# A change to a kernel

A Trainium2 kernel in Tile for eight cores. Each change is traced through the code before it is run; then its result is given, and at the end why.

## The inputs

From the reference program:

~~~python
D_MODEL = 2048
BATCH = 1
SEQ = 256
DEPTH = 1
RWKV_WIDTH = 1024
RWKV_HEAD_DIM = 64
RWKV_HEADS = RWKV_WIDTH // RWKV_HEAD_DIM
DECAY_LORA = 64
ICLR_LORA = 64
GN_EPS = 64e-5
MOBA_WIDTH = 1024
MOBA_HEAD_DIM = 64
MOBA_HEADS = MOBA_WIDTH // MOBA_HEAD_DIM
MOBA_BLOCK = 256
MOBA_TOPK = 3
QUERY_CHUNK = 16
RMS_EPS = 1e-6
NEG_INF = -1e30
IN_SPLITS = (RWKV_WIDTH, RWKV_WIDTH, RWKV_WIDTH, RWKV_WIDTH, DECAY_LORA, ICLR_LORA,
             MOBA_WIDTH, MOBA_WIDTH, MOBA_WIDTH, MOBA_WIDTH, D_MODEL, D_MODEL)
IN_COLS = 4 * RWKV_WIDTH + DECAY_LORA + ICLR_LORA + 4 * MOBA_WIDTH + 2 * D_MODEL
kernel_name = "hybrid_rwkv7_moba_gated_block"
_first_inputs = setup_float32
_narrow_inputs = setup_float32
~~~

The reference program's inputs, by name, type and shape, before any split over the cores:

~~~text
x: bfloat16 [1, 256, 2048]
norm_w: bfloat16 [1, 2048]
w_in: bfloat16 [1, 2048, 12416]
mu_r: bfloat16 [1, 1024]
mu_k: bfloat16 [1, 1024]
mu_v: bfloat16 [1, 1024]
mu_w: bfloat16 [1, 64]
mu_a: bfloat16 [1, 64]
w0: bfloat16 [1, 1024]
w_decay_up: bfloat16 [1, 64, 1024]
a0: bfloat16 [1, 1024]
w_iclr_up: bfloat16 [1, 64, 1024]
k_k: bfloat16 [1, 1024]
k_a: bfloat16 [1, 1024]
r_k: bfloat16 [1, 1024]
gn_w: bfloat16 [1, 1024]
gn_b: bfloat16 [1, 1024]
q_norm_w: bfloat16 [1, 64]
k_norm_w: bfloat16 [1, 64]
w_proj_rwkv: bfloat16 [1, 1024, 2048]
w_proj_moba: bfloat16 [1, 1024, 2048]
w_out: bfloat16 [1, 2048, 2048]
~~~

## The kernel

This version passes the check below.

~~~python
import contextlib
import numpy as np
import ml_dtypes
import concourse.bass as bass
import concourse.tile as tile
from concourse import mybir
from concourse.libnrt import (PhysicalAddress, get_dma_mask_from_physical, logical_to_physical_core_id)
ALL8 = ("core_a", "core_b", "hbm")
BF = mybir.dt.bfloat16
F32 = mybir.dt.float32
I32 = mybir.dt.int32
U16 = mybir.dt.uint16
AL = mybir.AluOpType
AF = mybir.ActivationFunctionType
AX = mybir.AxisListType
T = 256
KT = 16
CDEC = float(np.exp(-0.5))
def input_shard_spec():
    spec = {}
    for n in ("mu_r", "mu_k", "mu_v", "w0", "a0", "k_k", "k_a", "r_k", "gn_w", "gn_b"):
        spec[n] = (None, ALL8)
    for n in ("w_decay_up", "w_iclr_up", "w_proj_rwkv", "w_proj_moba", "w_out"):
        spec[n] = (None, None, ALL8)
    return spec
def _consts():
    i = np.arange(128)
    blk = (i[:, None] // 64) == (i[None, :] // 64)
    eye = np.eye(128)
    ii = i % 64
    j = np.arange(64)
    low = (j[None, :] < ii[:, None]) * 1.0
    upp = (j[None, :] > ii[:, None]) * 1.0
    c = [
        eye,
        eye - blk / 64.0,
        blk * 1.0,
        (i[:, None] < i[None, :]) * 1.0,
        (i[:, None] <= i[None, :]) * 1.0,
        (i[:, None] <= i[None, :]) * 1.0,
        low, upp, low, upp,
        np.where(i[None, :] > i[:, None], -1e30, 0.0),
        (j[None, :] == ii[:, None]) * 1.0,
        np.zeros((128, 64)),
    ]
    return np.concatenate(c, axis=1).astype(ml_dtypes.bfloat16)
def kernel(tc, ins, outs):
    nc = tc.nc
    out = outs[0]
    V, S, G, P = nc.vector, nc.scalar, nc.gpsimd, nc.tensor
    pid = nc.sync.partition_id()
    x = ins["x"][0]
    win = ins["w_in"][0].rearrange("(kt p) n -> p kt n", p=128)
    cdram = nc.inline_tensor(_consts(), name="kconsts")
    with (
        tc.sbuf_pool(name="sb", bufs=1) as sb,
        tc.sbuf_pool(name="lv", bufs=3) as lv,
        tc.psum_pool(name="ps", bufs=1) as ps,
    ):
        def st(shape, dt, name):
            return sb.tile(shape, dt, name=name)
        def pmm(shape, name, dt=F32):
            return ps.tile(shape, dt, name=name, tag="mm", bufs=2)
        def pc(shape, name, dt=F32):
            return ps.tile(shape, dt, name=name, tag="c", bufs=2)
        def pt(shape, name, dt=F32):
            return ps.tile(shape, dt, name=name, tag="t", bufs=2)
        yb_loc = st([128, T], BF, "yb_loc")
        yb_all = st([128, 8, T], BF, "yb_all")
        ya_loc = [st([128, 128], BF, f"ya_loc{h}") for h in range(2)]
        ya_all = [st([128, 8, 128], BF, f"ya_all{h}") for h in range(2)]
        m_loc = [st([128, n, 128], BF, f"m_loc{i}") for i, n in enumerate((2, 1, 1))]
        m_all = [st([128, 8, n, 128], BF, f"m_all{i}") for i, n in enumerate((2, 1, 1))]
        o_pieces = {(c, a): (st([128, n], BF, f"o_loc{c}{a}"), st([128, 8, n], BF, f"o_all{c}{a}"))
                    for c, a, n in ((0, 0, 256), (1, 0, 256))}
        shared = [yb_all, *ya_all, *m_all, *(p[1] for p in o_pieces.values())]
        for _, oa in o_pieces.values():
            V.memset(oa[:], 0.0)
        with tc.collective(
            replica_groups=[list(range(8))], shared_outs=[t[:] for t in shared], sems=8
        ) as cc:
            sem_of = dict(zip([id(t) for t in shared], cc.sems))
            def gather(dst, src, pat):
                sem = sem_of[id(dst)]
                inc = cc.remote_dma_broadcast_einops(dst[:], src[:], remote_sem=sem, repeat=pat)
                cc.wait_inc(sem, inc, acquire=[dst[:]])
            warm = st([128, 8], F32, "warm")
            V.memset(warm[:], 0.0)
            zer = st([128, 384], BF, "zer")
            V.memset(zer[:], 0.0)
            rowsA = st([16, 128], BF, "rowsA")
            rowsB = st([8, 128], BF, "rowsB")
            V.memset(rowsB[:], 0.0)
            rowsC = st([8, 128], BF, "rowsC")
            V.memset(rowsC[:], 0.0)
            xs = st([128, 2, 2048], BF, "xs")
            ident = st([128, 128], BF, "ident")
            cst = st([128, 9, 128], BF, "cst")
            cent, ones_b, causal, eye64 = cst[:, 0], cst[:, 1], cst[:, 7], cst[:, 8, 0:64]
            upper, blk64 = cst[:, 2:5].bitcast(U16), cst[:, 5:7].bitcast(U16)
            wup = st([128, 128], BF, "wup")
            early = ("w0", "a0", "mu_l", "mu_k", "k_k", "k_a")
            late = ("mu_r", "r_k", "mu_v", "gn_w", "gn_b", "q_norm_w", "k_norm_w")
            def vrow(eng, n):
                t, i = (rowsB, early.index(n)) if n in early else (rowsC, late.index(n))
                if n in ("q_norm_w", "k_norm_w"):
                    eng.dma_start(out=t[i:i + 1, :].rearrange("p (a b) -> p a b", a=2),
                                  in_=ins[n][0:1, :].unsqueeze(1).broadcast_to([1, 2, 64]))
                elif n == "mu_l":
                    eng.dma_start(out=t[i:i + 1, 0:64], in_=ins["mu_w"][0:1, :])
                    eng.dma_start(out=t[i:i + 1, 64:128], in_=ins["mu_a"][0:1, :])
                else:
                    eng.dma_start(out=t[i:i + 1, :], in_=ins[n][0:1, :])
            def wload(name, base, width, dyn=True, cut=1):
                t = st([128, KT, width], BF, name)
                for i in range(cut):
                    ks = slice(i * KT // cut, (i + 1) * KT // cut)
                    src = win[:, ks, bass.ds(pid * width + base, width)] if dyn else win[:, ks, base:base + width]
                    nc.sync.dma_start(out=t[:, ks], in_=src)
                return t
            S.dma_start(out=rowsA[:], in_=ins["norm_w"][0].rearrange("(a b) -> a b", b=128))
            S.dma_start(out=ident[:], in_=cdram[:, 0:128])
            S.activation(out=warm[:], in_=warm[:], func=AF.Exp)
            for h in range(2):
                for tt in range(2):
                    nc.sync.dma_start(out=xs[:, tt, h * 1024:(h + 1) * 1024],
                                      in_=x[tt * 128:(tt + 1) * 128, h * 1024:(h + 1) * 1024])
            vrow(S, "mu_l")
            for n in ("w0", "a0"):
                vrow(G, n)
            G.dma_start(out=wup[0:64, :], in_=ins["w_decay_up"][0])
            G.dma_start(out=wup[64:128, :], in_=ins["w_iclr_up"][0])
            w_l = st([128, KT, 128], BF, "w_l")
            for h in range(2):
                ks = slice(8 * h, 8 * h + 8)
                nc.sync.dma_start(out=w_l[:, ks], in_=win[:, ks, 4096:4224])
                for n in (("mu_k", "k_k", "k_a"), ())[h]:
                    vrow(nc.sync, n)
            w_k = wload("w_k", 1024, 128, cut=4)
            for n in ("mu_r", "r_k"):
                vrow(nc.sync, n)
            cview = cdram[:, 128:1280].rearrange("p (a b) -> p a b", b=128)
            nc.sync.dma_start(out=cst[:, 0:2], in_=cview[:, 0:2])
            w_gb = st([128, KT, 256], BF, "w_gb")
            for h in range(2):
                ks = slice(8 * h, 8 * h + 8)
                nc.sync.dma_start(out=w_gb[:, ks], in_=win[:, ks, bass.ds(pid * 256 + 10368, 256)])
                for n in (("mu_v", "gn_w"), ("gn_b",))[h]:
                    vrow(nc.sync, n)
            nc.sync.dma_start(out=cst[:, 2:9], in_=cview[:, 2:9])
            for n in ("q_norm_w", "k_norm_w"):
                vrow(nc.sync, n)
            w_r = wload("w_r", 0, 128)
            w_v = wload("w_v", 2048, 128)
            w_q = wload("w_q", 4224, 128)
            w_kq = wload("w_kq", 5248, 128)
            w_za = wload("w_za", 3072, 128)
            w_zb = wload("w_zb", 7296, 128)
            w_vq = wload("w_vq", 6272, 128)
            w_ga = wload("w_ga", 8320, 256)
            w_m = st([128, 8, 256], BF, "w_m")
            nc.sync.dma_start(out=w_m[:], in_=ins["w_proj_moba"][0].rearrange("(kt p) n -> p kt n", p=128))
            w_r2 = st([128, 8, 256], BF, "w_r2")
            nc.sync.dma_start(out=w_r2[:], in_=ins["w_proj_rwkv"][0].rearrange("(kt p) n -> p kt n", p=128))
            w_o = st([128, KT, 256], BF, "w_o")
            xo = st([128, 2, 256], BF, "xo")
            def load_wo(h, eng):
                ks = slice(8 * h, 8 * h + 8)
                eng.memset(w_o[0:1, 8 * h, 0:1], 0.0)
                nc.sync.dma_start(out=w_o[:, ks],
                                  in_=ins["w_out"][0].rearrange("(kt p) n -> p kt n", p=128)[:, ks])
            nhalf = st([128, 8], F32, "nhalf")
            V.memset(nhalf[:], -0.5)
            PE, DVE, ACT, POOL = (mybir.EngineType.PE, mybir.EngineType.DVE, mybir.EngineType.Activation,
                                  mybir.EngineType.Pool)
            order = contextlib.ExitStack()
            order.enter_context(tc.manual_schedule(engines={PE, DVE, ACT}))
            head = contextlib.ExitStack()
            head.enter_context(tc.manual_schedule(engines={POOL}))
            X = ps.tile([128, 3, 2, 64], F32, name="X", tag="X", bufs=1)
            for _ in range(11):
                P.matmul(X[:].rearrange("p a b c -> p (a b c)"), lhsT=zer[:, 0:128], rhs=zer[:], start=True,
                         stop=False, skip_group_check=True)
            ones = st([128, 128], F32, "ones")
            G.memset(ones[:], 1.0)
            one = st([128, T], F32, "one")
            G.memset(one[:], 1.0)
            cs = st([128, T + 1], F32, "cs")
            G.memset(cs[:, 0:1], 0.0)
            ss = st([128, 2, 2], F32, "ss")
            sqj = st([128, 2, 1024], BF, "sqj")
            def sumsq(eng, tt, h):
                sl = xs[:, tt, 1024 * h:1024 * h + 1024]
                if eng is S:
                    S.activation(out=sqj[:, 0], in_=sl, func=AF.Square, accum_out=ss[:, tt, h:h + 1])
                else:
                    V.tensor_tensor_reduce(out=sqj[:, 1], in0=sl, in1=sl, scale=1.0, scalar=0.0,
                                           op0=AL.mult, op1=AL.add, accum_out=ss[:, tt, h:h + 1])
            def rsqrt_pool(src, n, scale, eps, name):
                v = st([128, n], F32, f"{name}_v")
                V.tensor_scalar(out=v[:], in0=src, scalar1=scale, scalar2=eps, op0=AL.mult, op1=AL.add)
                r = st([128, n], F32, f"{name}_r")
                G.tensor_tensor(out=r[:], in0=v[:], in1=nhalf[:, 0:n], op=AL.pow)
                return r
            sumsq(V, 0, 0)
            sumsq(S, 1, 0)
            vpsA = pc([128, 16], "vpsA", BF)
            P.transpose(out=vpsA[:], in_=rowsA[:], identity=ident[0:16, 0:16])
            gv = st([128, 16], F32, "gv")
            V.tensor_copy(out=gv[:], in_=vpsA[:])
            hT = [None] * KT
            def pz(shape, name, dt=F32):
                return ps.tile(shape, dt, name=name, tag="Z", bufs=1)
            TPS = (pc, pmm, pt, pt, pc, pz, pc, pt)
            def transposed(q, eng):
                tp = TPS[q]([128, 2, T], f"tp{q}")
                for tt in range(2):
                    for j in range(2):
                        kt = q * 2 + j
                        P.matmul(tp[:, j, tt * 128:(tt + 1) * 128], lhsT=xs[:, tt, kt * 128:(kt + 1) * 128],
                                 rhs=ident[:], start=True, stop=True)
                ht = st([128, 2, T], BF, f"hT{q}")
                if eng is S:
                    for j in range(2):
                        S.activation(out=ht[:, j], in_=tp[:, j], func=AF.Copy,
                                     scale=gv[:, 2 * q + j:2 * q + j + 1])
                else:
                    V.tensor_tensor(out=ht[:], in0=tp[:],
                                    in1=gv[:, 2 * q:2 * q + 2].unsqueeze(2).broadcast_to([128, 2, T]), op=AL.mult)
                hT[2 * q:2 * q + 2] = [ht[:, 0], ht[:, 1]]
            for q in range(4):
                transposed(q, V)
            sumsq(S, 0, 1)
            sumsq(S, 1, 1)
            for q, eng in ((4, V), (5, S), (6, S), (7, V)):
                transposed(q, eng)
            vx = st([128, 2], F32, "vx")
            G.tensor_tensor(out=vx[:], in0=ss[:, :, 0], in1=ss[:, :, 1], op=AL.add)
            G.tensor_scalar(out=vx[:], in0=vx[:], scalar1=1.0 / 2048, scalar2=1e-6, op0=AL.mult, op1=AL.add)
            rstd = st([128, 2], F32, "rstd")
            G.tensor_tensor(out=rstd[:], in0=vx[:], in1=nhalf[:, 0:2], op=AL.pow)
            def proj(w, name, c0=0, alloc=pmm):
                acc = alloc([128, T], name)
                for kt in range(KT):
                    P.matmul(acc[:], lhsT=w[:, kt, c0:c0 + 128], rhs=hT[kt], start=kt == 0, stop=kt == KT - 1)
                    yield
                return acc
            def proj_tok(w, name):
                acc = pmm([128, 2, 128], name)
                for kt in range(KT):
                    for tt in range(2):
                        P.matmul(acc[:, tt], lhsT=hT[kt][:, tt * 128:(tt + 1) * 128], rhs=w[:, kt],
                                 start=kt + tt == 0, stop=kt == KT - 1, skip_group_check=True)
                    yield
                return acc
            def scaled(acc, name):
                p = st([128, T], F32, f"p_{name}")
                V.tensor_tensor(out=p[:], in0=acc[:], in1=rB[:], op=AL.mult)
                return p
            def shifted(acc, dst, name, omu, mu):
                p = scaled(acc, name)
                V.tensor_scalar(out=dst[:], in0=p[:], scalar1=omu, scalar2=None, op0=AL.mult)
                V.scalar_tensor_tensor(out=dst[:, 1:T], in0=p[:, 0:T - 1], scalar=mu, in1=dst[:, 1:T],
                                       op0=AL.mult, op1=AL.add)
            def advance(gen, n):
                for _ in range(n):
                    next(gen)
            def finished(gen):
                while True:
                    try:
                        next(gen)
                    except StopIteration as e:
                        return e.value
            thb = st([128, 2, T], F32, "th_gb")
            tha = st([128, 2, T], F32, "th_ga")
            waiting = []
            def flush(n=-1):
                while waiting and n:
                    waiting.pop(0)()
                    n -= 1
            def do_gb(cg):
                acc = yield from proj(w_gb, f"acc_gb{cg}", cg * 128)
                def evacuate():
                    p = scaled(acc, f"gb{cg}")
                    S.activation(out=thb[:, cg], in_=p[:], func=AF.Tanh, scale=0.5)
                waiting.append(evacuate)
            def do_ga(c):
                cl = slice(c * 128, (c + 1) * 128)
                acc = pmm([128, 2, 128], f"acc_ga{c}")
                for kt in range(KT):
                    for cg in range(2):
                        P.matmul(acc[:, cg], lhsT=w_ga[:, kt, cg * 128:(cg + 1) * 128], rhs=hT[kt][:, cl],
                                 start=kt + cg == 0, stop=kt == KT - 1, skip_group_check=True)
                    yield
                def evacuate():
                    p = st([128, 2, 128], F32, f"p_ga{c}")
                    V.tensor_tensor(out=p[:], in0=acc[:], in1=rB[:, cl].unsqueeze(1).broadcast_to([128, 2, 128]),
                                    op=AL.mult)
                    S.activation(out=tha[:, :, cl], in_=p[:], func=AF.Tanh, scale=0.5)
                waiting.append(evacuate)
            rS, rk = st([128, T], F32, "rS"), st([128, T], BF, "rk")
            qkw = st([128, 1], F32, "qkw")
            def do_r():
                acc = yield from proj(w_r, "acc_r")
                shifted(acc, rS, "rS", om["mu_r"][:], col["mu_r"])
                V.tensor_tensor(out=RA[:, :, 1], in0=rS[:].rearrange("p (c t) -> p c t", c=2), in1=Ei[:, :, 1:129],
                                op=AL.mult)
                V.scalar_tensor_tensor(out=rk[:], in0=rS[:], scalar=col["r_k"], in1=k2[:], op0=AL.mult, op1=AL.mult)
            vS = st([128, T], BF, "vS")
            def do_v():
                acc = yield from proj(w_v, "acc_v")
                shifted(acc, vS, "vS", om["mu_v"][:], col["mu_v"])
            raws = {}
            caus3 = st([128, 3, 128], BF, "caus3")
            def do_tok(nm, w):
                acc = (yield from proj_tok(w, f"acc_{nm}"))[:].rearrange("p a (h d) -> p (a h) d", h=2)
                if nm == "q":
                    raws[nm] = st([128, 4, 64], F32, f"raw_{nm}")
                    S.copy(out=raws[nm][:], in_=acc)
                else:
                    raws[nm] = acc
            zs = st([128, T], F32, "zs")
            def do_za():
                acc = yield from proj(w_za, "acc_za")
                p = []
                def evacuate():
                    p.append(scaled(acc, "za"))
                def gate():
                    thz = st([128, T], F32, "thz")
                    S.activation(out=thz[:], in_=p[0][:], func=AF.Tanh, scale=0.5)
                    V.scalar_tensor_tensor(out=zs[:], in0=thz[:], scalar=1.0, in1=p[0][:], op0=AL.add, op1=AL.mult)
                waiting.extend((evacuate, gate))
            def do_vq():
                acc = yield from proj_tok(w_vq, "vacc")
                def evacuate():
                    for tt in range(2):
                        S.activation(out=vB[:, tt].rearrange("p (h e) -> p h e", h=2)[:, :, 0:64],
                                     in_=acc[:, tt].rearrange("p (h d) -> p h d", h=2), func=AF.Copy,
                                     scale=rstd[:, tt:tt + 1])
                waiting.append(evacuate)
            zsb = st([128, T], F32, "zsb")
            def px(shape, name):
                return ps.tile(shape, F32, name=name, tag="X", bufs=1)
            def do_zb():
                acc = yield from proj(w_zb, "acc_zb", alloc=px)
                p = []
                def evacuate():
                    p.append(scaled(acc, "zb"))
                def gate():
                    thzb = st([128, T], F32, "thzb")
                    S.activation(out=thzb[:], in_=p[0][:], func=AF.Tanh, scale=0.5)
                    V.scalar_tensor_tensor(out=zsb[:], in0=thzb[:], scalar=1.0, in1=p[0][:], op0=AL.add,
                                           op1=AL.mult)
                waiting.extend((evacuate, gate))
            jobs = [("gb0", do_gb(0)), ("gb1", do_gb(1)), ("r", do_r()), ("v", do_v()), ("q", do_tok("q", w_q)),
                    ("k", do_tok("k", w_kq)), ("za", do_za()), ("zb", do_zb()), ("vq", do_vq()), ("ga0", do_ga(0)), ("ga1", do_ga(1))]
            left = {}
            def fill(n):
                while n and jobs:
                    nm, gen = jobs[0]
                    next(gen)
                    n -= 1
                    left[nm] = left.get(nm, KT) - 1
                    if not left[nm]:
                        finished(gen)
                        jobs.pop(0)
            def need(name):
                while any(nm == name for nm, _ in jobs):
                    finished(jobs.pop(0)[1])
            def idle(n):
                for _ in range(n):
                    P.matmul(X[:].rearrange("p a b c -> p (a b c)"), lhsT=zer[:, 0:128], rhs=zer[:], start=False,
                             stop=False, skip_group_check=True)
            def columns_pe(rows, n):
                vps = (pc, pt)[n]([128, 8], f"vps{n}", BF)
                P.transpose(out=vps[:], in_=rows[:], identity=ident[0:8, 0:8])
                return vps
            def columns(vps, n):
                vec = st([128, 8], F32, f"vec{n}")
                V.tensor_copy(out=vec[:], in_=vps[:])
                return vec
            gl = proj(w_l, "acc_l")
            rps = pt([128, T], "rps")
            advance(gl, 11)
            for tt in range(2):
                dg = st([128, 128], F32, f"dg{tt}")
                S.activation(out=dg[:], in_=ident[:], func=AF.Copy, scale=rstd[:, tt:tt + 1])
                P.matmul(rps[:, tt * 128:(tt + 1) * 128], lhsT=ones[:], rhs=dg[:], start=True, stop=True)
            rB = st([128, T], F32, "rB")
            S.copy(out=rB[:], in_=rps[:])
            advance(gl, 3)
            vec = columns(columns_pe(rowsB, 0), 0)
            col = {n: vec[:, i:i + 1] for i, n in enumerate(early)}
            om = {}
            def one_minus(*ns):
                for n in ns:
                    om[n] = st([128, 1], F32, f"om_{n}")
                    G.tensor_scalar(out=om[n][:], in0=col[n], scalar1=-1.0, scalar2=1.0, op0=AL.mult, op1=AL.add)
            one_minus("mu_l")
            hw = st([128, 2], F32, "hw")
            G.tensor_scalar(out=hw[:], in0=vec[:, 0:2], scalar1=0.5, scalar2=None, op0=AL.mult)
            one_minus("mu_k")
            kkh = st([128, 1], F32, "kkh")
            G.tensor_scalar(out=kkh[:], in0=col["k_k"], scalar1=-0.5, scalar2=None, op0=AL.mult)
            ka = st([128, 2], F32, "ka")
            G.tensor_scalar(out=ka[:, 0:1], in0=col["k_a"], scalar1=0.5, scalar2=None, op0=AL.mult)
            G.tensor_scalar(out=ka[:, 1:2], in0=col["k_a"], scalar1=-0.5, scalar2=1.0, op0=AL.mult, op1=AL.add)
            NA0 = [st([128, 2, 2, 64], BF, f"NA0{h}") for h in range(2)]
            for h in range(2):
                G.memset(NA0[h][:], 0.0)
            acc = finished(gl)
            xl = st([128, T], F32, "xl")
            shifted(acc, xl, "xl", om["mu_l"][:], col["mu_l"])
            xwa = st([128, T], BF, "xwa")
            S.activation(out=xwa[0:64], in_=xl[0:64], func=AF.Tanh)
            V.tensor_copy(out=xwa[64:128], in_=xl[64:128])
            acc = finished(proj(w_k, "acc_k"))
            ups = pc([128, T], "ups")
            P.matmul(ups[:], lhsT=wup[0:64, :], rhs=xwa[0:64, :], start=True, stop=True)
            aps_ = pc([128, T], "aps_")
            P.matmul(aps_[:], lhsT=wup[64:128, :], rhs=xwa[64:128, :], start=True, stop=True)
            tu = st([128, T], F32, "tu")
            S.activation(out=tu[:], in_=ups[:], func=AF.Tanh, scale=0.5, bias=hw[:, 0:1])
            ta = st([128, T], F32, "ta")
            S.activation(out=ta[:], in_=aps_[:], func=AF.Tanh, scale=0.5, bias=hw[:, 1:2])
            kf = st([128, T], F32, "kf")
            G.tensor_scalar(out=kf[:], in0=ta[:], scalar1=ka[:, 0:1], scalar2=ka[:, 1:2], op0=AL.mult, op1=AL.add)
            M0 = [[st([128, 3, 128], BF, f"M0{c}{h}") for h in range(2)] for c in range(2)]
            for h in range(2):
                for c in range(2):
                    G.memset(M0[c][h][:], 0.0)
            kS = st([128, T], F32, "kS")
            shifted(acc, kS, "kS", om["mu_k"][:], col["mu_k"])
            ksq = st([128, T], BF, "ksq")
            S.activation(out=ksq[:], in_=kS[:], func=AF.Square, scale=col["k_k"])
            V.tensor_tensor_scan(out=cs[:, 1:T + 1], data0=one[:], data1=tu[:], initial=0.0, op0=AL.add, op1=AL.add)
            refs = st([128, 5], F32, "refs")
            V.tensor_scalar(out=refs[:, 0:2], in0=cs[:, 64:193:128], scalar1=CDEC / 2, scalar2=None, op0=AL.mult)
            V.tensor_scalar(out=refs[:, 2:4], in0=cs[:, 64:193:128], scalar1=-CDEC / 2, scalar2=None, op0=AL.mult)
            Ei = st([128, 2, 129], F32, "Ei")
            En = st([128, 2, 128], F32, "En")
            def e_pos(c):
                S.activation(out=Ei[:, c], in_=cs[:, c * 128:c * 128 + 129], func=AF.Exp, scale=-CDEC / 2,
                             bias=refs[:, c:c + 1])
            def e_neg(c):
                S.activation(out=En[:, c], in_=cs[:, c * 128 + 1:c * 128 + 129], func=AF.Exp, scale=CDEC / 2,
                             bias=refs[:, 2 + c:3 + c])
            e_pos(0)
            e_pos(1)
            e_neg(0)
            e_neg(1)
            b2 = st([128, T], F32, "b2")
            V.scalar_tensor_tensor(out=b2[:], in0=ta[:], scalar=1.0, in1=kS[:], op0=AL.add, op1=AL.mult)
            N21 = st([128, 2, 2, 128], BF, "N21")
            ZfP = st([128, 2, 2, 128], BF, "ZfP")
            Gs = [st([128, 3, 2, 64], BF, f"Gs{i}") for i in range(2)]
            U = st([128, 3, 2, 64], BF, "U")
            BtP, KtP = st([128, 2, 2, 128], BF, "BtP"), st([128, 2, 2, 128], BF, "KtP")
            knP = st([128, 2, T], BF, "knP")
            vB = st([128, 2, 384], BF, "vB")
            for t in (N21, BtP, KtP, ZfP, *Gs, U, knP, vB):
                G.memset(t[:], 0.0)
            kss = pc([128, 2, 2], "kss")
            idle(3)
            fill(9)
            for c in range(2):
                P.matmul(kss[:, c], lhsT=ksq[:, c * 128:(c + 1) * 128], rhs=ones_b[:, ::64], start=True, stop=True)
            kmx = st([128, 4], F32, "kmx")
            V.tensor_scalar(out=kmx[:], in0=kss[:].rearrange("p a b -> p (a b)"), scalar1=1e-24, scalar2=None,
                            op0=AL.max)
            rec = st([128, 4, 64], BF, "rec")
            V.reciprocal(out=kmx[:], in_=kmx[:])
            V.tensor_copy(out=rec[:], in_=kmx[:].unsqueeze(2).broadcast_to([128, 4, 64]))
            RA = st([128, 2, 2, 128], BF, "RA")
            V.scalar_tensor_tensor(out=RA[:, :, 0], in0=kS[:].rearrange("p (c t) -> p c t", c=2), scalar=col["k_k"],
                                   in1=Ei[:, :, 0:128], op0=AL.mult, op1=AL.mult)
            fill(7)
            rbc = pc([128, 2, 128], "rbc")
            for c in range(2):
                P.matmul(rbc[:, c], lhsT=rec[:, 2 * c:2 * c + 2].rearrange("p a b -> p (a b)"), rhs=ident[:], start=True,
                         stop=True)
            fill(2)
            P.matmul(X[:, 2], lhsT=RA[:, 1, 0], rhs=ident[:], start=False, stop=False, skip_group_check=True)
            b3 = st([128, 2, 128], F32, "b3")
            V.scalar_tensor_tensor(out=b3[:], in0=b2[:].rearrange("p (c t) -> p c t", c=2), scalar=kkh[:], in1=rbc[:],
                                   op0=AL.mult, op1=AL.mult)
            Bt = st([128, 2, 128], BF, "Bt")
            V.tensor_tensor(out=Bt[:], in0=b3[:], in1=En[:], op=AL.mult)
            flush()
            fill(10)
            lo, hi = slice(0, 64), slice(64, 128)
            for h in range(2):
                hs = slice(h * 64, h * 64 + 64)
                pN = pt([64, 2, 64], f"pN{h}")
                pA = pc([128, 2, 2, 64], f"pA{h}")
                for c in range(2):
                    for bs in (lo, hi):
                        P.matmul(pA[bs, c, 0], lhsT=RA[hs, c, 0, bs], rhs=Bt[hs, c, bs], start=True, stop=True)
                        P.matmul(pA[bs, c, 1], lhsT=Bt[hs, c, bs], rhs=RA[hs, c, 0, bs], start=True, stop=True)
                    P.matmul(pN[:, c], lhsT=Bt[hs, c, lo], rhs=RA[hs, c, 0, hi], start=True, stop=True)
                V.copy_predicated(out=NA0[h][:], mask=blk64.rearrange("p c (k j) -> p c k j", k=2), data=pA[:])
                S.copy(out=N21[lo, h, :, hi], in_=pN[:])
            fill(4)
            vpsC = columns_pe(rowsC, 1)
            Zp = ps.tile([128, 2, 2, 64], F32, name="Zp", tag="Z", bufs=1)
            Z1 = st([128, 2, 2, 64], BF, "Z1")
            for h in range(2):
                V.tensor_tensor(out=Z1[:, h], in0=NA0[h][:, :, 1], in1=eye64.unsqueeze(1).broadcast_to([128, 2, 64]),
                                op=AL.add)
            vecC = columns(vpsC, 1)
            col.update({n: vecC[:, i:i + 1] for i, n in enumerate(late)})
            one_minus("mu_r", "mu_v")
            G.tensor_tensor(out=qkw[:], in0=col["q_norm_w"], in1=col["k_norm_w"], op=AL.mult)
            S.activation(out=refs[:, 4:5], in_=refs[:, 1:2], func=AF.Exp, scale=-1.0, bias=refs[:, 0:1])
            head.close()
            k2 = st([128, T], F32, "k2")
            Kt = st([128, 2, 128], BF, "Kt")
            NA = NA0
            Zs = Z1
            for lev in range(6):
                nx = [None, None]
                sqs = []
                fill((0, 2, 2, 2, 2, 3)[lev])
                if lev < 5:
                    k = 2 if lev < 4 else 1
                    for h in range(2):
                        sq = pc([128, 2, 2, 64], f"sq{lev}{h}")
                        sqs.append(sq)
                        nx[h] = lv.tile([128, 2, 2, 64], BF, name=f"NA{lev + 1}_{h}", tag=f"NA{h}")
                        for c in range(2):
                            for bs in (lo, hi):
                                P.matmul(sq[bs, c, 0], lhsT=NA[h][bs, c, 1], rhs=NA[h][bs, c, 0], start=True, stop=True)
                                if k == 2:
                                    P.matmul(sq[bs, c, 1], lhsT=NA[h][bs, c, 0], rhs=NA[h][bs, c, 1], start=True,
                                             stop=True)
                if lev == 0:
                    P.matmul(Zp[:], lhsT=ident[:], rhs=Z1[:], start=True, stop=False, skip_group_check=True)
                else:
                    for h in range(2):
                        for c in range(2):
                            for bs in (lo, hi):
                                P.matmul(Zp[bs, h, c], lhsT=NA[h][bs, c, 0], rhs=Zs[bs, h, c], start=False,
                                         stop=lev == 5, skip_group_check=True)
                if lev < 5:
                    S.copy(out=nx[0][:, :, 0:k], in_=sqs[0][:, :, 0:k])
                    V.tensor_copy(out=nx[1][:, :, 0:k], in_=sqs[1][:, :, 0:k])
                if 0 < lev < 5:
                    Zs = lv.tile([128, 2, 2, 64], BF, name=f"Zs{lev}", tag="Zs")
                    S.copy(out=Zs[:], in_=Zp[:])
                if lev == 1:
                    V.tensor_tensor(out=k2[:], in0=kf[:], in1=kS[:], op=AL.mult)
                if lev == 2:
                    V.tensor_tensor(out=Kt[:], in0=k2[:].rearrange("p (c t) -> p c t", c=2), in1=En[:], op=AL.mult)
                    for padded, t in ((BtP, Bt), (KtP, Kt)):
                        for h in range(2):
                            hs = slice(h * 64, h * 64 + 64)
                            G.tensor_copy(out=padded[hs, h], in_=t[hs])
                NA = nx
            for bs in (lo, hi):
                S.copy(out=ZfP[bs, :, :, bs], in_=Zp[bs])
            flush()
            need("r")
            fill(4)
            tkp = pt([128, 2, 128], "tkp", BF)
            P.transpose(out=tkp[:, 0], in_=Bt[:, 0], identity=ident[:])
            P.transpose(out=tkp[:, 1], in_=Kt[:, 0], identity=ident[:])
            tok = st([128, 2, 128], BF, "tok")
            S.copy(out=tok[:], in_=tkp[:])
            fill(11)
            for c in range(2):
                pps = [pt([128, 3, 128], f"pp{c}{h}") for h in range(2)]
                for h in range(2):
                    P.matmul(pps[h][:, 0:2], lhsT=KtP[:, h, c], rhs=RA[:, c], start=True, stop=True)
                    P.matmul(pps[h][:, 2], lhsT=BtP[:, h, c], rhs=RA[:, c, 1], start=True, stop=True)
                for h in range(2):
                    V.copy_predicated(out=M0[c][h][:], mask=upper, data=pps[h][:])
                fill(8)
            need("v")
            fill(2)
            vcp = pt([128, 2, 128], "vcp")
            for c in range(2):
                P.matmul(vcp[:, c], lhsT=vS[:, c * 128:(c + 1) * 128], rhs=cent, start=True, stop=True)
            Vc = st([128, 2, 128], BF, "Vc")
            S.copy(out=Vc[:], in_=vcp[:])
            Up = ps.tile([128, 3, 2, 64], F32, name="Up", tag="Z", bufs=1)
            P.matmul(Up[:].rearrange("p a b c -> p (a b c)"), lhsT=zer[:, 0:128], rhs=zer[:], start=True, stop=False,
                     skip_group_check=True)
            fill(2)
            bps = pt([128, T], "bps")
            P.matmul(bps[:], lhsT=ones_b, rhs=rk[:], start=True, stop=True)
            bon = st([128, T], F32, "bon")
            V.tensor_tensor(out=bon[:], in0=bps[:], in1=vS[:], op=AL.mult)
            fill(1)
            need("q")
            for c in range(2):
                for h in range(2):
                    P.matmul(X[:, c, h], lhsT=M0[c][h][:, 0], rhs=Vc[:, c, h * 64:h * 64 + 64], start=False,
                             stop=False, skip_group_check=True)
            epr = st([128, 2], F32, "epr")
            V.tensor_scalar(out=epr[:], in0=vx[:], scalar1=1e-6, scalar2=None, op0=AL.mult)
            def qk_rms(nm, ms):
                V.scalar_tensor_tensor(out=ms[:].rearrange("p (t h) -> p t h", t=2),
                                       in0=ms[:].rearrange("p (t h) -> p t h", t=2), scalar=1.0 / 64,
                                       in1=epr[:].unsqueeze(2).broadcast_to([128, 2, 2]), op0=AL.mult, op1=AL.add)
                rr = st([128, 4], F32, f"rr_{nm}")
                G.tensor_tensor(out=rr[:], in0=ms[:], in1=nhalf[:, 0:4], op=AL.pow)
                return rr
            def qk_norm(nm, rr):
                nt = st([128, 4, 64], BF, f"nt_{nm}")
                V.tensor_tensor(out=nt[:], in0=raws[nm][:, :],
                                in1=rr[:].unsqueeze(2).broadcast_to([128, 4, 64]), op=AL.mult)
                return nt
            rw_q = raws["q"][:]
            sq_q = st([128, 4, 64], F32, "sq_q")
            ms_q = st([128, 4], F32, "ms_q")
            V.tensor_tensor(out=sq_q[:], in0=rw_q, in1=rw_q, op=AL.mult)
            V.tensor_reduce(out=ms_q[:], in_=sq_q[:], axis=AX.X, op=AL.add)
            rr_q = qk_rms("q", ms_q)
            def evac(dst, src, bs):
                S.copy(out=dst[bs], in_=src[bs])
            for b, bs in enumerate((lo, hi)):
                evac(Gs[b], X, bs)
                fill(6)
                for h in range(2):
                    P.matmul(Up[:, 0, h], lhsT=ZfP[:, h, 0], rhs=Gs[b][:, 0, h], start=False, stop=True,
                             skip_group_check=True)
                for h in range(2):
                    P.matmul(Up[:, 1:3, h], lhsT=ZfP[:, h, 1], rhs=Gs[b][:, 1:3, h], start=False, stop=bs is lo,
                             skip_group_check=True)
                evac(U, Up, bs)
                fill(6)
                if bs is lo:
                    for h in range(2):
                        P.matmul(X[:, 0, h], lhsT=N21[:, h, 0], rhs=U[:, 0, h], start=False, stop=True,
                                 skip_group_check=True)
                    for h in range(2):
                        P.matmul(X[:, 1:3, h], lhsT=N21[:, h, 1], rhs=U[:, 1:3, h], start=False, stop=True,
                                 skip_group_check=True)
            need("k")
            ms_k = st([128, 4], F32, "ms_k")
            sq_k = st([128, 64], BF, "sq_k")
            def k_squares(*idx):
                for i in idx:
                    S.activation(out=sq_k[:], in_=raws["k"][:, i], func=AF.Square,
                                 accum_out=ms_k[:, i:i + 1])
            w1p = pc([128, 128], "w1p", BF)
            P.transpose(out=w1p[:], in_=U[:, 2].rearrange("p a b -> p (a b)"), identity=ident[:])
            W1T = st([128, 128], BF, "W1T")
            k_squares(0, 1)
            S.copy(out=W1T[:], in_=w1p[:])
            k_squares(2, 3)
            spm = pc([128, 128], "spm")
            P.matmul(spm[:], lhsT=tok[:, 1], rhs=Vc[:, 0], start=True, stop=False)
            P.matmul(spm[:], lhsT=tok[:, 0], rhs=U[:, 0], start=False, stop=True)
            nt_q = qk_norm("q", rr_q)
            Sbd = st([128, 128], BF, "Sbd")
            V.scalar_tensor_tensor(out=Sbd[:], in0=spm[:], scalar=refs[:, 4:5], in1=ones_b, op0=AL.mult, op1=AL.mult)
            rr_k = qk_rms("k", ms_k)
            fill(5)
            P.matmul(Up[:, 1], lhsT=W1T[:], rhs=Sbd[:], start=False, stop=True, skip_group_check=True)
            U1 = st([128, 2, 64], BF, "U1")
            V.tensor_copy(out=U1[:], in_=Up[:, 1])
            Us = [U[:, 0], U1[:]]
            def Ymm(c):
                Y = pc([128, 2, 64], f"Y{c}")
                if c:
                    P.matmul(Y[:], lhsT=RA[:, 1, 1], rhs=Sbd[:], start=True, stop=False, skip_group_check=True)
                for h in range(2):
                    hs = slice(h * 64, h * 64 + 64)
                    P.matmul(Y[:, h], lhsT=M0[c][h][:, 1], rhs=Vc[:, c, hs], start=c == 0, stop=False,
                             skip_group_check=True)
                    P.matmul(Y[:, h], lhsT=M0[c][h][:, 2], rhs=Us[c][:, h], start=False, stop=True,
                             skip_group_check=True)
                ysq = st([128, 64], BF, f"ysq{c}")
                yss = st([128, 2], F32, f"yss{c}")
                for h in range(2):
                    S.activation(out=ysq[:], in_=Y[:, h], func=AF.Square, accum_out=yss[:, h:h + 1])
                return Y, rsqrt_pool(yss[:], 2, 1.0 / 64, 64e-5, f"yr{c}")
            def Ynorm(c, Y, yr):
                yn = st([128, 2, 64], BF, f"yn{c}")
                V.tensor_tensor(out=yn[:], in0=Y[:], in1=yr[:].unsqueeze(2).broadcast_to([128, 2, 64]), op=AL.mult)
                return yn
            def ya_out(c, ytp):
                cl = slice(c * 128, (c + 1) * 128)
                y1 = st([128, 128], F32, f"y1{c}")
                S.activation(out=y1[:], in_=ytp[:], func=AF.Identity, scale=col["gn_w"], bias=col["gn_b"])
                G.tensor_tensor(out=y1[:], in0=y1[:], in1=bon[:, cl], op=AL.add)
                G.tensor_tensor(out=ya_loc[c][:], in0=y1[:], in1=zs[:, cl], op=AL.mult)
                gather(ya_all[c], ya_loc[c], "R p f -> S p R f")
            G.memset(caus3[:, 1], 0.0)
            G.tensor_copy(out=caus3[:, 0], in_=causal)
            G.tensor_copy(out=caus3[:, 2], in_=causal)
            Y0 = Ymm(0)
            fill(5)
            nt_k = qk_norm("k", rr_k)
            Y1 = Ymm(1)
            yn = [Ynorm(0, *Y0)]
            tps = []
            for nm, nt in (("q", nt_q), ("k", nt_k)):
                tp_ = pt([128, 2, 128], f"tp_{nm}", BF)
                for tt in range(2):
                    P.transpose(out=tp_[:, tt], in_=nt[:, 2 * tt:2 * tt + 2].rearrange("p a b -> p (a b)"),
                                identity=ident[:])
                tps.append(tp_)
                if nm == "q":
                    need("za")
                    fill(4)
                    flush(1)
            qn = st([128, T], BF, "qn")
            S.activation(out=qn[:], in_=tps[0][:].rearrange("p a b -> p (a b)"), func=AF.Copy, scale=qkw[:])
            for h in range(2):
                hs = slice(h * 64, h * 64 + 64)
                V.tensor_copy(out=knP[hs, h], in_=tps[1][hs].rearrange("p a b -> p (a b)"))
            yn.append(Ynorm(1, *Y1))
            flush(1)
            fill(7)
            sps = []
            for h in range(2):
                sp = pt([128, 384], f"sp{h}")
                P.matmul(sp[:], lhsT=ident[:], rhs=caus3[:].rearrange("p a b -> p (a b)"), start=True, stop=False,
                         skip_group_check=True)
                sps.append(sp)
            ytps = [pc([128, 128], f"ytp{c}", BF) for c in range(2)]
            for c in range(2):
                P.transpose(out=ytps[c][:], in_=yn[c][:].rearrange("p a b -> p (a b)"), identity=ident[:])
            for c in range(2):
                ya_out(c, ytps[c])
            load_wo(0, G)
            for h in range(2):
                sp = sps[h]
                P.matmul(sp[:, 0:128], lhsT=qn[:, 0:128], rhs=knP[:, h, 0:128], start=False, stop=False,
                         skip_group_check=True)
                P.matmul(sp[:, 128:384], lhsT=qn[:, 128:256], rhs=knP[:, h], start=False, stop=True,
                         skip_group_check=True)
            pes, sms = [], []
            for h in range(2):
                sp = sps[h]
                mx = st([128, 2], F32, f"mx{h}")
                V.reduce_max(out=mx[:, 0:1], in_=sp[:, 0:128], axis=AX.X)
                V.reduce_max(out=mx[:, 1:2], in_=sp[:, 128:384], axis=AX.X)
                nm_ = st([128, 2], F32, f"nm{h}")
                V.tensor_scalar(out=nm_[:], in0=mx[:], scalar1=-0.125, scalar2=None, op0=AL.mult)
                pe = st([128, 384], BF, f"pe{h}")
                sm = st([128, 2], F32, f"sm{h}")
                S.activation(out=pe[:, 0:128], in_=sp[:, 0:128], func=AF.Exp, scale=0.125, bias=nm_[:, 0:1],
                             accum_out=sm[:, 0:1])
                S.activation(out=pe[:, 128:384], in_=sp[:, 128:384], func=AF.Exp, scale=0.125, bias=nm_[:, 1:2],
                             accum_out=sm[:, 1:2])
                pes.append(pe)
                sms.append(sm)
            need("zb")
            flush(1)
            for h in range(2):
                pe = pes[h]
                rc = st([128, 2], F32, f"rc{h}")
                V.reciprocal(out=rc[:], in_=sms[h][:])
                V.tensor_scalar(out=pe[:, 0:128], in0=pe[:, 0:128], scalar1=rc[:, 0:1], scalar2=None, op0=AL.mult)
                V.tensor_scalar(out=pe[:, 128:384], in0=pe[:, 128:384], scalar1=rc[:, 1:2], scalar2=None, op0=AL.mult)
            flush(1)
            fill(18)
            PTs = st([128, 2, 3, 128], BF, "PTs")
            for h in range(2):
                ptp = pt([128, 3, 128], f"ptp{h}", BF)
                for j in range(3):
                    P.transpose(out=ptp[:, j], in_=pes[h][:, j * 128:(j + 1) * 128], identity=ident[:])
                V.tensor_copy(out=PTs[:, h], in_=ptp[:])
                fill((4, 5)[h])
            flush()
            oP = pt([128, T], "oP")
            for h in range(2):
                hs = slice(h * 128, h * 128 + 128)
                P.matmul(oP[:], lhsT=vB[:, 0, hs], rhs=PTs[:, h, 0:2], start=h == 0, stop=False,
                         skip_group_check=True)
                P.matmul(oP[:, 128:256], lhsT=vB[:, 1, hs], rhs=PTs[:, h, 2], start=False, stop=h == 1,
                         skip_group_check=True)
            V.tensor_tensor(out=yb_loc[:], in0=oP[:], in1=zsb[:], op=AL.mult)
            gather(yb_all, yb_loc, "R p f -> S p R f")
            load_wo(1, V)
            nc.sync.dma_start(out=xo[:], in_=x[:, bass.ds(pid * 256, 256)].rearrange("(tt p) f -> p tt f", p=128))
            need("ga0")
            flush()
            fill(10)
            for c in range(2):
                cl = slice(c * 128, (c + 1) * 128)
                pa = pt([128, 2, 128], f"pa{c}")
                tA = st([128, 2, 128], F32, f"tA{c}")
                def pa_mm(cg):
                    for r in range(8):
                        P.matmul(pa[:, cg], lhsT=w_r2[:, r, cg * 128:(cg + 1) * 128], rhs=ya_all[c][:, r],
                                 start=r == 0, stop=r == 7)
                def pb_mm(cg):
                    pb = pc([128, 128], f"pb{c}{cg}")
                    for r in range(8):
                        P.matmul(pb[:], lhsT=w_m[:, r, cg * 128:(cg + 1) * 128], rhs=yb_all[:, r, cl],
                                 start=r == 0, stop=r == 7)
                    return pb
                def merge(cg, pb, dst):
                    tB = st([128, 128], F32, f"tB{c}{cg}")
                    V.scalar_tensor_tensor(out=tB[:], in0=thb[:, cg, cl], scalar=1.0, in1=pb[:], op0=AL.add,
                                           op1=AL.mult)
                    V.tensor_tensor(out=dst, in0=tA[:, cg], in1=tB[:], op=AL.add)
                for cg in range(2):
                    pa_mm(cg)
                V.scalar_tensor_tensor(out=tA[:], in0=tha[:, :, cl], scalar=1.0, in1=pa[:], op0=AL.add, op1=AL.mult)
                for cg in range(2):
                    merge(cg, pb_mm(cg), m_loc[0][:, cg] if c == 0 else m_loc[1 + cg][:, 0])
                    if c or cg:
                        i = c * (1 + cg)
                        gather(m_all[i], m_loc[i], "R p a f -> S p R a f")
                if c == 0:
                    need("ga1")
                    flush()
            for c in range(2):
                po = pmm([128, 256], f"po{c}")
                for cg in range(2):
                    for r in range(8):
                        P.matmul(po[:], lhsT=m_all[0][:, r, cg] if c == 0 else m_all[1 + cg][:, r, 0],
                                 rhs=w_o[:, 2 * r + cg], start=r + cg == 0, stop=r == 7 and cg == 1)
                ol, oa = o_pieces[c, 0]
                V.scalar_tensor_tensor(out=ol[:], in0=po[:], scalar=0.25, in1=xo[:, c], op0=AL.mult, op1=AL.add)
            order.close()
            for c in range(2):
                ol, oa = o_pieces[c, 0]
                sem = sem_of[id(oa)]
                for arm in tc.SwitchCoreId([POOL], n=128):
                    me = arm.logical % 8
                    phys = [logical_to_physical_core_id(arm.logical - me + r, 0) for r in range(8)]
                    masks = [get_dma_mask_from_physical(p, phys[0]) for p in phys]
                    to = PhysicalAddress.from_phys(phys[0])
                    cc.remote_dma(oa[:, me], ol[:], remote_sem=sem, pid=to.pnc, routing_id=to.rid,
                                  dma_engine_mask=masks[me])
                    if me == 0:
                        cc.wait_inc(sem, sum(bin(m).count("1") for m in masks), acquire=[oa[:]])
                nc.sync.dma_start(out=out[0, c * 128:(c + 1) * 128, :].rearrange("p (r f) -> p r f", r=8),
                                  in_=oa[:])
~~~

## The check

Each version is built for the chip and then run in the instruction-level simulator with its race detector on. The run must end, and the outputs must be finite and agree with the reference within bounds. A version can fail by a data race, a semaphore race, a deadlock, NaN or inf, wrong values, a read of memory that it has not written, or a refusal by the build. The simulator fills memory that was never written with NaN and refuses most reads of bytes that still belong to an earlier tile. Tile gives a tile its slot at its first write; tiles of one tag take their slots in the order in which the code first writes them, while other ready work may be reordered; a deadlock over slots is found when the kernel is built.

## Change 1, to the kernel above

~~~diff
--- before.py
+++ after.py
@@ -74,8 +74,6 @@
         o_pieces = {(c, a): (st([128, n], BF, f"o_loc{c}{a}"), st([128, 8, n], BF, f"o_all{c}{a}"))
                     for c, a, n in ((0, 0, 256), (1, 0, 256))}
         shared = [yb_all, *ya_all, *m_all, *(p[1] for p in o_pieces.values())]
-        for _, oa in o_pieces.values():
-            V.memset(oa[:], 0.0)
         with tc.collective(
             replica_groups=[list(range(8))], shared_outs=[t[:] for t in shared], sems=8
         ) as cc:
~~~

### Trace

1. The diff has one hunk. It deletes `for _, oa in o_pieces.values(): V.memset(oa[:], 0.0)`. The buffers touched are `o_all00` and `o_all10`, each [128, 8, 256] BF, 4096 bytes per partition, in pool `sb`, each with its own name and `bufs=1`. No PSUM bank, shape or index changes. No semaphore call written in the kernel changes.

2. Placement: does a tile lose its slot when its first write goes? `shared_outs=[t[:] for t in shared]` still names both tiles. `yb_all`, `ya_all*` and `m_all*` stand in the same list with no memset before the collective. A shared tile therefore needs no local write ahead of the `with`. Sizes are untouched, so space closes.

3. Ordering: the deleted instructions were the first two on the Vector engine. Their followers are `V.memset(warm[:], 0.0)` and `V.memset(zer[:], 0.0)`, which share no bytes with `oa`. What disappears is the order from memset to remote write, and with one writer fewer there is no new pair to race. No later Vector step relied on the memsets as a signal.

4. Semaphore counts: `cc.wait_inc(sem, sum(bin(m).count("1") for m in masks), ...)` counts the mask bits of eight senders, for `oa` at c = 0 and again at c = 1, on two different `sem_of` entries. A memset raises neither count. There are eight shared tiles (1 + 2 + 3 + 2) for `sems=8`, unchanged. No hang comes from here.

5. Who writes `oa` now? The only remaining write is `cc.remote_dma(oa[:, me], ol[:], remote_sem=sem, pid=to.pnc, routing_id=to.rid, ...)`. The target is `to = PhysicalAddress.from_phys(phys[0])`, and `phys[0]` is made from `arm.logical - me + 0`, the first core of the group.
   - Arm logical 0: me = 0, destination core 0, slice `oa[:, 0]`.
   - Arm logical 3: me = 3, `phys[0]` is again core 0, slice `oa[:, 3]` of core 0.
   - Arm logical 7: me = 7, core 0, slice `oa[:, 7]`.
   
   Core 0 receives all eight slices, 8 × 256 columns, so its `oa` is full. Cores 1 to 7 receive nothing in either `oa`.

6. Who reads `oa`? After the arm loop stands `nc.sync.dma_start(out=out[0, c * 128:(c + 1) * 128, :].rearrange(...), in_=oa[:])`. It is outside `for arm in tc.SwitchCoreId(...)` and outside `if me == 0`, so all eight cores issue it, twice each. On core 0 the read follows `wait_inc(..., acquire=[oa[:]])`. The Trainium skill's DMA page says that data has landed once the full completion count has arrived, so core 0's read closes with correct values.

7. On cores 1 to 7, does any other line supply these bytes? `o_pieces` appears in `shared`, in the unpacking `ol, oa = o_pieces[c, 0]`, and in the deleted loop. The final `V.scalar_tensor_tensor` writes `ol` alone. The gathers write `yb_all`, `ya_all` and `m_all`, never `oa`. The zeros from the deleted memset were the only content of these 128 × 2048 elements on seven cores, and nothing replaces them.

8. What do those bytes hold? The tiles have their own names in `sb` with one buffer, so no earlier tile with the same tag held the slot. The simulator would then refuse nothing as another tile's data. The bytes are never written, which it fills with NaN. The DMA at c = 0 copies NaN to rows 0 to 127 of `out` on cores 1 to 7, and the DMA at c = 1 copies it to rows 128 to 255.

9. Could the build object first? In the builder's view `oa` is still written, by the `acquire`. The fault is per core at run time, so a refusal at build time does not follow from the printed lines.

10. Does the check look at these cores? How the eight copies of `out` are compared is not printed. Zeros on seven cores passed, so their values are evidently not compared as full results. The rule that outputs must be finite, and that memory read must have been written, can still reach them.

11. Weighing: core 0's result is intact, and order, counts and space hold. The fault is certain on every schedule: seven cores copy never-written `oa` to `out`. Since that memory carries NaN and is not refused as a stale tile, the forecast is NaN in the output. An explicit unwritten-read report is the near alternative, and a pass remains possible only if cores 1 to 7 are ignored entirely.

Verdict before the run: it produces NaN or inf (chance of passing: 12 in 100).

### Result

The version read memory that it had not written, or went out of bounds.

~~~text
concourse.bass_interp.WorkerFailure: Worker process crashed during simulation: 2 (exit code 1), 3 (exit code 1), 4 (exit code 1), 6 (exit code 1), 8 (exit code 1)
Worker 2 raised RuntimeError: Attempt to read data for sbuf tensor o_all00_118 (id: 19) accessed memory that's uninitialized
(The other workers' errors are in this exception's `raised`, and on stderr.)
~~~

## Why change 1 failed

Another version passed the same check. Against the failing version:

~~~diff
--- before.py
+++ after.py
@@ -456,7 +456,7 @@
             BtP, KtP = st([128, 2, 2, 128], BF, "BtP"), st([128, 2, 2, 128], BF, "KtP")
             knP = st([128, 2, T], BF, "knP")
             vB = st([128, 2, 384], BF, "vB")
-            for t in (N21, BtP, KtP, ZfP, *Gs, U, knP, vB):
+            for t in (N21, BtP, KtP, ZfP, *Gs, U, knP, vB, *(p[1] for p in o_pieces.values())):
                 G.memset(t[:], 0.0)
             kss = pc([128, 2, 2], "kss")
             idle(3)
~~~

The change deletes `V.memset(oa[:], 0.0)`, the only write that filled both `o_all` tiles on every core. What remains is `cc.remote_dma(oa[:, me], ol[:], ...)`, aimed at `phys[0]`, the core whose `me` is 0. Eight arms fill the eight slices of that one core; the other seven cores receive nothing.

The final `nc.sync.dma_start(out=out[0, c * 128:(c + 1) * 128, :]..., in_=oa[:])` stands outside the arm loop, so every core executes it. `wait_inc` sits under `if me == 0` and only declares a count, so it supplies no bytes elsewhere. On a core with `me` other than 0 the first of these DMAs, c = 0, reads `o_all00`, never written there. Worker 2 stops exactly at that tile, `o_all00_118`. The rule, that a read of unwritten memory fails, is the checker's, from the message and the stated check.

The repair adds `*(p[1] for p in o_pieces.values())` to the loop running `G.memset(t[:], 0.0)`, so both tiles are again written on every core before the output DMA. This cures the read by defining the bytes.

On a chip (not run) the gathered result on the receiving core does not depend on the memset, since all eight slices are overwritten. The other seven cores would store leftover SBUF bytes in `out`; whether anything uses those copies is not printed.

The trace in hindsight. Steps 5 to 7 decided it: all sends go to core 0, every core reads `oa`, and only the deleted memset wrote it on the other seven.

Step 8 is false in "The DMA at c = 0 copies NaN to rows 0 to 127 of `out`", and in the same claim for c = 1: the simulator refused the read of uninitialized `o_all00` and the worker crashed, so no NaN was carried on. Step 11 repeats this in "the forecast is NaN in the output", and ranked the explicit report only second.

The result bears out step 9, since the kernel built and failed in simulation. It leaves open the doubt in step 10 about how the copies are compared, since the failing run crashed on the read. Step 10's "evidently not compared as full results" is a sound inference from the passing kernel, in which seven cores store zeros, but the comparison itself is not printed. No second fault was named.

To carry over. When a memset of a remotely filled SBUF buffer is removed, list for each core which sends reach it and which local reads run there; a DMA that reads it outside the receiving arm, on a core that receives nothing and where no other line writes it, makes an uninitialized read that the simulator refuses at the DMA.
